# A change to a kernel

A Trainium2 kernel in Tile for eight cores. Each change is traced through the code before it is run; then its result is given, and at the end why.

## The inputs

From the reference program:

~~~python
D_MODEL = 1024
BATCH = 1
SEQ = 512
DEPTH = 2
GRID_W = 64
CTX_LEN = 256
N_MOD = 9
D_FF = 2816
MACARON = 0.5
A_HEADS = 8
QK_NOPE = 64
QK_ROPE = 32
V_DIM = 64
Q_RANK = 384
KV_RANK = 256
A_WIDTH = A_HEADS * V_DIM
ATTN_SCALE = 1.0 / math.sqrt(QK_NOPE + QK_ROPE)
ROPE_BASE = 10000.0
Q_BLOCK = 128
CHUNK = 128
B_GROUPS = 4
B_GROUP_CH = 128
B_WIDTH = B_GROUPS * B_GROUP_CH
OFF_KV = Q_RANK
OFF_KR = Q_RANK + KV_RANK
OFF_B = OFF_KR + QK_ROPE
IN_E = OFF_B + 2 * B_WIDTH
CONV_W = 31
LN_EPS = 1e-5
RMS_EPS = 1e-6
ALPHA = (2 * DEPTH) ** 0.25
BETA = (8 * DEPTH) ** -0.25
N_EVEN = (DEPTH + 1) // 2
N_ODD = DEPTH // 2
kernel_name = "hybrid_mla_gmlp_conformer_dit"
_first_inputs = setup_float32
_narrow_inputs = setup_float32
~~~

## The kernel

This version passes the check below. Parts that the changes do not touch are left out, as marked.

~~~python
import math
import ml_dtypes
import numpy as np
import concourse.bass as bass
from concourse import mybir
BF = mybir.dt.bfloat16
F32 = mybir.dt.float32
F16 = mybir.dt.float16
I32 = mybir.dt.int32
ACT = mybir.ActivationFunctionType
ALU = mybir.AluOpType
AX = mybir.AxisListType
G8 = [list(range(8))]
ALL8 = ("core_a", "core_b", "hbm")
ALPHA = 4.0 ** 0.25
BO = (2, 0, 1)
SCALE = 1.0 / math.sqrt(96.0)
def input_shard_spec():
    return {
        "c": (None, ALL8),
        "c_ctx": (ALL8,),
        "w_mod": (None, ALL8, None),
        "ffn_w2": (None, None, ALL8, None),
        "e_w_s": (None, None, ("core_b", "hbm"), None),
        "e_b_s": (None, None, ("core_b", "hbm")),
        "o_w_dw": (None, None, ALL8),
        "o_b_dw": (None, ALL8),
    }
# ... lines 29 to 46 left out
def kernel(tc, ins, outs):
    nc = tc.nc
    from contextlib import ExitStack
    with ExitStack() as es:
        pool = es.enter_context(tc.sbuf_pool(name="sb", bufs=1))
        psum = es.enter_context(tc.psum_pool(name="ps", bufs=1))
        _build(tc, nc, pool, psum, ins, outs[0])
def _build(tc, nc, pool, psum, ins, out):
    V, S, T = nc.vector, nc.scalar, nc.tensor
    def sb(shape, dt, name, tag=None, bufs=1):
        return pool.tile(shape, dt, name=name, tag=tag or name, bufs=bufs)
    def ps(shape, dt, tag, name=None):
        return psum.tile(shape, dt, name=name or tag, tag=tag, bufs={"gu": 2, "y": 3, "m": 3}[tag])
    def coll(out_ap, in_ap, stream, **kw):
        with tc.collective(replica_groups=G8, shared_outs=[out_ap], sems=1, stream=stream) as cc:
            (r,) = cc.sems
            inc = cc.remote_dma_broadcast_einops(out_ap, in_ap, remote_sem=r, **kw)
            cc.wait_inc(r, inc, acquire=[out_ap])
    rope_np, mask_np = _tables()
    bf = ml_dtypes.bfloat16
    ident_d = nc.inline_tensor(np.eye(128, dtype=np.float32).astype(bf), name="ident_c")
    rope_d = nc.inline_tensor(rope_np, name="rope_c")
    mask_d = nc.inline_tensor(mask_np, name="mask_c")
    def hold(ap):
        V.memset(ap, 0.0)
    cT = sb([128, 2], BF, "cT")
    nc.sync.dma_start(out=cT[:, 0:1], in_=ins["c"][0:1, :].rearrange("o (p f) -> (o p) f", f=1))
    nc.sync.dma_start(out=cT[:, 1:2], in_=ins["c_ctx"][:].rearrange("(p f) -> p f", f=1))
    wm0a = sb([128, 3072], BF, "wm0a")
    for h in range(2):
        nc.sync.dma_start(out=wm0a[:, 1536 * h:1536 * h + 1536], in_=ins["w_mod"][0, :, 1536 * h:1536 * h + 1536])
    ident = sb([128, 128], BF, "ident")
    nc.scalar.dma_start(out=ident[:], in_=ident_d[:])
    stg1 = sb([72, 128], BF, "stg1")
    nc.scalar.dma_start(out=stg1[:], in_=ins["b_mod"][0].rearrange("(k f) -> k f", f=128))
    xs = [sb([128, 2, 1024], BF, f"x{b}", tag="x", bufs=2) for b in range(3)]
    xsrc = [ins["x"][0, 0:256, :], ins["x"][0, 256:512, :], ins["ctx"][0, :, :]]
    def load_x(b):
        nc.sync.dma_start(out=xs[b][:], in_=xsrc[b].rearrange("(j p) d -> p j d", p=128))
    load_x(BO[0])
    stg0 = sb([128, 128], BF, "stg0")
    nc.scalar.dma_start(out=stg0[0:48, :], in_=ins["ln_g"].rearrange("l t (k f) -> (l t k) f", f=128))
    nc.scalar.dma_start(out=stg0[48:96, :], in_=ins["ln_b"].rearrange("l t (k f) -> (l t k) f", f=128))
    nc.scalar.dma_start(out=stg0[96:99, :], in_=ins["e_q_norm"].rearrange("o (k f) -> (o k) f", f=128))
    nc.scalar.dma_start(out=stg0[99:101, :], in_=ins["e_kv_norm"].rearrange("o (k f) -> (o k) f", f=128))
    nc.scalar.dma_start(out=stg0[101:109, :], in_=ins["o_ln_g"].rearrange("o (k f) -> (o k) f", f=128))
    nc.scalar.dma_start(out=stg0[109:117, :], in_=ins["o_ln_b"].rearrange("o (k f) -> (o k) f", f=128))
    nc.scalar.dma_start(out=stg0[117:125, :], in_=ins["o_b_out"].rearrange("o (k f) -> (o k) f", f=128))
    nc.scalar.dma_start(out=stg0[125:126, :], in_=ins["o_b_dw"][:, :])
    pid = nc.sync.partition_id()
    xown = sb([96, 1024], BF, "xown", tag="fo", bufs=2)
    w13 = {}
    w2 = {}
    def alloc_w13(l, f):
        w13[l, f] = sb([128, 8, 2, 352], BF, f"w13_{l}{f}", tag="w13", bufs=2)
    def load_w13(l, f, h):
        for u in range(2):
            nc.sync.dma_start(
                out=w13[l, f][:, 4 * h:4 * h + 4, u, :],
                in_=ins["ffn_w13"][l, f, 512 * h:512 * h + 512, bass.ds(pid * 352 + u * 2816, 352)].rearrange("(k p) c -> p k c", p=128))
    def load_w2(l, f):
        t = sb([128, 3, 1024], BF, f"w2_{l}{f}", tag="w2", bufs=2)
        nc.sync.dma_start(out=t[:, 0:2, :], in_=ins["ffn_w2"][l, f, 0:256, :].rearrange("(c p) d -> p c d", p=128))
        nc.sync.dma_start(out=t[0:96, 2, :], in_=ins["ffn_w2"][l, f, 256:352, :])
        w2[l, f] = t
    alloc_w13(0, 0)
    ones1k = sb([128, 128], BF, "ones1k")
    V.memset(ones1k[:], 1.0 / 1024)
    ones_f = sb([128, 128], F32, "ones_f")
    V.memset(ones_f[:], 1.0)
    ident_h = sb([128, 128], F16, "ident_h")
    V.tensor_copy(ident_h[:], ident[:])
    def transpose_params(stg, n, name):
        p = ps([128, 128], BF, "m")
        T.transpose(p[:, 0:n], stg[0:n, :], ident[0:n, 0:n])
        t = sb([128, n], F32, name)
        V.tensor_copy(t[:], p[:, 0:n])
        return t
    cs32 = sb([128, 2], F32, "cs32")
    S.activation(cs32[:], cT[:], ACT.Silu)
    csil = sb([128, 2, 2], BF, "csil")
    V.tensor_copy(csil[:, 0, :], cs32[:])
    V.tensor_tensor(csil[:, 1, :], cs32[:], csil[:, 0, :], op=ALU.subtract)
    bm0 = transpose_params(stg1, 72, "bm0")
    mods = {}
    def mod_exchange(l, c0, srcs, bm, name, hold_ap=None):
        n = sum(x[1] for x in srcs)
        pm = ps([128, n, 2, 2], F32, "m")
        ci = 0
        for t, cnt in srcs:
            for c in range(cnt):
                T.matmul(pm[:, ci, :, :], lhsT=t[:, c * 128:(c + 1) * 128], rhs=csil[:], start=True, stop=True)
                ci += 1
        part = sb([128, n, 2], F32, "part" + name)
        plo = sb([128, n, 2], F32, "plo" + name, tag="tmp", bufs=3)
        S.copy(plo[:], pm[:, :, 1, :])
        V.tensor_tensor(part[:], pm[:, :, 0, :], plo[:], op=ALU.add)
        rc = sb([128, 8, n, 2], F32, "modrc" + name, tag="modrc")
        if hold_ap is not None:
            hold(hold_ap)
        coll(rc[:], part[:], "mod", repeat="R p c w -> S p R c w")
        m = sb([128, n, 2], F32, "mod" + name)
        V.tensor_reduce(m[:], rc[:].rearrange("p r c w -> p c w r"), axis=AX.X, op=ALU.add)
        V.tensor_tensor(m[:], m[:], bm[:, c0:c0 + n].unsqueeze(2).to_broadcast([128, n, 2]), op=ALU.add)
        for i in range(n // 8):
            mods[l, c0 // 8 + i] = m[:, 8 * i:8 * i + 8, :]
    mod_exchange(0, 0, [(wm0a, 24)], bm0, "0a", hold_ap=w13[0, 0][0:1, 0, 0, 0:1])
    load_w13(0, 0, 0)
    load_w13(0, 0, 1)
    load_w2(0, 0)
    nc.sync.dma_start(out=xown[0:32, :], in_=ins["x"][0, bass.ds(pid * 32, 32), :])
    nc.sync.dma_start(out=xown[32:64, :], in_=ins["x"][0, bass.ds(pid * 32 + 256, 32), :])
    nc.sync.dma_start(out=xown[64:96, :], in_=ins["ctx"][0, bass.ds(pid * 32, 32), :])
    load_x(BO[1])
    wm0b = sb([128, 6144], BF, "wm0b", tag="wout")
    for h in range(4):
        nc.sync.dma_start(out=wm0b[:, 1536 * h:1536 * h + 1536], in_=ins["w_mod"][0, :, 3072 + 1536 * h: 4608 + 1536 * h])
    nc.sync.dma_start(out=stg0[126:127, :], in_=ins["o_b_pw1"][:, bass.ds(pid * 128, 128)])
    nc.sync.dma_start(out=stg0[127:128, :], in_=ins["o_b_pw1"][:, bass.ds(pid * 128 + 1024, 128)])
    load_x(BO[2])
    ropeT = sb([96, 2, 64], F32, "ropeT")
    nc.sync.dma_start(out=ropeT[64:96, :, :], in_=rope_d[bass.ds(pid, 1), :, :, :].rearrange("o p a t -> (o p) a t"))
    maskT = sb([128, 8], F32, "maskT")
    nc.sync.dma_start(out=maskT[:], in_=mask_d[bass.ds(pid, 1), :, :].rearrange("o p r -> (o p) r"))
    wsn = sb([32, 4, 128], BF, "wsn")
    nc.sync.dma_start(out=wsn[:], in_=ins["e_w_s"][0].rearrange("g i j -> i g j"))
    w_qup = sb([128, 3, 768], BF, "w_qup", tag="w_qup")
    w_in = sb([128, 8, 1696], BF, "w_in", tag="wbig")
    w_kvup = sb([128, 2, 1024], BF, "w_kvup")
    sc1 = sb([128, 8, 2], F32, "sc1")
    V.tensor_scalar(sc1[:], mods[0, 1], 1.0, None, op0=ALU.add)
    def load_h0(b):
        h = sb([128, 8, 256], F16, f"h0_{b}", tag=f"hx{b}", bufs=1)
        w = 1 if b == 2 else 0
        for kk in range(2):
            p = ps([128, 4, 256], BF, "y")
            for k in range(4):
                for j in range(2):
                    T.transpose(p[:, k, j * 128:(j + 1) * 128],
                                xs[b][:, j, (kk * 4 + k) * 128:(kk * 4 + k + 1) * 128], ident[:])
            for k in range(4):
                kq = kk * 4 + k
                if k % 2 == 0:
                    V.tensor_scalar(h[:, kq, :], p[:, k, :], sc1[:, kq, w:w + 1], mods[0, 0][:, kq, w:w + 1],
                                    op0=ALU.mult, op1=ALU.add)
                else:
                    S.activation(h[:, kq, :], p[:, k, :], ACT.Identity, bias=mods[0, 0][:, kq, w:w + 1],
                                 scale=sc1[:, kq, w:w + 1])
        return h
    h0 = {BO[0]: load_h0(BO[0])}
    def bc(ap, n):
        return ap.unsqueeze(2).to_broadcast([128, 8, n])
    def rsqrt(v, shape, key):
        y = sb(shape, F32, "rs_y" + key, tag="rs_y" + key, bufs=2)
        t = sb(shape, F32, "rs_t" + key, tag="rs_t" + key, bufs=2)
        V.tensor_scalar(y[:].bitcast(I32), v.bitcast(I32), -0.5, 1597463007.0, op0=ALU.mult, op1=ALU.add)
        for _ in range(2):
            V.tensor_tensor(t[:], y[:], y[:], op=ALU.mult)
            V.scalar_tensor_tensor(t[:], t[:], -0.5, v, op0=ALU.mult, op1=ALU.mult)
            V.scalar_tensor_tensor(y[:], t[:], 1.5, y[:], op0=ALU.add, op1=ALU.mult)
        return y
    def ffn(b, hk, l, f, gates):
        wg, wd = w13[l, f], w2[l, f]
        ms = (128, 128, 96)
        hid = sb([128, 3, 256], F16, "hid", bufs=2)
        for c in range(3):
            m = ms[c]
            gu = ps([128, 2, 256], F32, "gu")
            for u in range(2):
                for k in range(8):
                    T.matmul(gu[0:m, u, :], lhsT=wg[:, k, u, c * 128:c * 128 + m], rhs=hk(k),
                             start=(k == 0), stop=(k == 7))
            sg = sb([128, 256], F32, "sg", bufs=2)
            S.activation(sg[0:m, :], gu[0:m, 0, :], ACT.Silu)
            V.scalar_tensor_tensor(hid[0:m, c, :], sg[0:m, :], 1.0 / 64, gu[0:m, 1, :], op0=ALU.mult, op1=ALU.mult)
        send = sb([128, 8, 8, 32], F16, "send", tag="send", bufs=2)
        ys = {}
        def mm(fe, cs):
            if fe // 2 not in ys:
                ys[fe // 2] = ps([128, 2, 256], F32, "y")
            for c in cs:
                T.matmul(ys[fe // 2][:, fe % 2, :], lhsT=wd[0:ms[c], c, fe * 128:(fe + 1) * 128],
                         rhs=hid[0:ms[c], c, :], start=(c == 0), stop=(c == 2))
        def evac(fe):
            o = send[:, :, fe, :]
            src = ys[fe // 2][:, fe % 2, :].rearrange("p (s i) -> p s i", s=8)
            if fe % 2 == 0:
                S.activation(o, src, ACT.Identity, scale=gates[:, fe:fe + 1])
            else:
                V.tensor_scalar(o, src, gates[:, fe:fe + 1], None, op0=ALU.mult)
        for fe in (0, 2, 4):
            mm(fe, (0, 1))
        for fe in (0, 2, 4):
            mm(fe, (2,))
        for fe in (1, 3, 5):
            mm(fe, (0, 1, 2))
            evac(fe - 1)
            evac(fe)
        for fe in (6, 7):
            mm(fe, (0, 1, 2))
        evac(6)
        evac(7)
        recv = sb([128, 8, 8, 32], F16, f"recv{b}", tag=f"recv{b}", bufs=1)
        coll(recv[:], send[:], f"s{b}", rearrange="R p S k i -> S p R k i")
        return recv
    def rs_sum(b, recv):
        p = ps([128, 8, 32], F32, "m")
        for r in range(8):
            T.matmul(p[:], lhsT=ident[:], rhs=recv[:, r, :, :], start=(r == 0), stop=(r == 7))
        z = sb([128, 8, 32], F32, "z", bufs=2)
        V.scalar_tensor_tensor(z[:], lat[b][:], ALPHA, p[:], op0=ALU.mult, op1=ALU.add)
        return z
    def ln_stats(z, n, key=""):
        zz = sb([128, 8, 2, n], F16, "zz" + key, bufs=2)
        S.activation(zz[:, :, 1, :], z, ACT.Square, scale=1.0 / 32)
        V.tensor_copy(zz[:, :, 0, :], z)
        st = ps([128, 2, n], F32, "m")
        for k in range(8):
            T.matmul(st[:], lhsT=ones1k[:], rhs=zz[:, k, :, :], start=(k == 0), stop=(k == 7))
        ms = sb([128, 2, n], F32, "ms" + key, bufs=2)
        V.tensor_copy(ms[:], st[:])
        v = sb([128, n], F32, "var" + key, bufs=2)
        V.scalar_tensor_tensor(v[:], ms[:, 0, :], -1.0, ms[:, 0, :], op0=ALU.mult, op1=ALU.mult)
        V.scalar_tensor_tensor(v[:], ms[:, 1, :], 1024.0, v[:], op0=ALU.mult, op1=ALU.add)
        V.tensor_scalar(v[:], v[:], 0.0, 1e-5, op0=ALU.max, op1=ALU.add)
        rstd = rsqrt(v[:], [128, n], "l" + key)
        xh = sb([128, 8, n], F32, "xh" + key, bufs=2)
        V.tensor_tensor(xh[:], z, ms[:, 0, :].unsqueeze(1).to_broadcast([128, 8, n]), op=ALU.subtract)
        V.tensor_tensor(xh[:], xh[:], rstd[:].unsqueeze(1).to_broadcast([128, 8, n]), op=ALU.mult)
        return xh
    def affine(o, xh, A, B, n):
        t = sb([128, 8, n], F32, f"aff{n}", bufs=2)
        V.tensor_tensor(t[:], xh[:], bc(A, n), op=ALU.mult)
        V.tensor_tensor(o, t[:], bc(B, n), op=ALU.add)
    def new_lat(b, xh, g, bb):
        t = sb([128, 8, 32], F32, f"lat{b}", tag=f"lat{b}", bufs=1)
        affine(t[:], xh, g, bb, 32)
        lat[b] = t
    def allgather_h(b, h):
        r = sb([128, 8, 8, 32], F16, f"hh{b}", tag=f"hx{b}", bufs=1)
        coll(r[:], h, f"s{b}", repeat="R p k i -> S p R k i")
        return lambda k: r[:, :, k, :]
    PT = None
    def coef(l, i, l2, j, w):
        g = PT[:, (l * 3 + i) * 8:(l * 3 + i) * 8 + 8]
        bb = PT[:, 48 + (l * 3 + i) * 8:48 + (l * 3 + i) * 8 + 8]
        sc, sh = mods[l2, 3 * j + 1][:, :, w], mods[l2, 3 * j][:, :, w]
        nm = f"cf{l}{i}{w}"
        A = sb([128, 8], F32, nm + "A")
        B = sb([128, 8], F32, nm + "B")
        V.scalar_tensor_tensor(A[:], sc, 1.0, g, op0=ALU.add, op1=ALU.mult)
        V.scalar_tensor_tensor(B[:], sc, 1.0, bb, op0=ALU.add, op1=ALU.mult)
        V.tensor_tensor(B[:], B[:], sh, op=ALU.add)
        return A, B
    def gate(l, j, w, wt):
        t = sb([128, 8], F32, f"gate{l}{j}{w}")
        V.tensor_scalar(t[:], mods[l, 3 * j + 2][:, :, w], wt, None, op0=ALU.mult)
        return t
    def lng(l, i):
        o = (l * 3 + i) * 8
        return PT[:, o:o + 8], PT[:, 48 + o:48 + o + 8]
    g00 = [gate(0, 0, 0, 32.0), None, gate(0, 0, 1, 32.0)]
    g00[1] = g00[0]
    rec = [None] * 3
    rec[2] = ffn(2, lambda k: h0[2][:, k, :], 0, 0, g00[2])
    h0[0] = load_h0(0)
    PT = transpose_params(stg0, 128, "PT")
    lat = [None] * 3
    po = ps([128, 8, 96], BF, "m")
    for k in range(8):
        T.transpose(po[:, k, :], xown[:, k * 128:(k + 1) * 128], ident[0:96, 0:96])
    for b in range(3):
        lat[b] = sb([128, 8, 32], F32, f"lat0_{b}", tag=f"lat{b}", bufs=1)
        V.tensor_copy(lat[b][:], po[:, :, b * 32:(b + 1) * 32])
    mod_exchange(0, 24, [(wm0b, 48)], bm0, "0b", hold_ap=w_in[0:1, 0, 0:1])
    for h in range(2):
        nc.sync.dma_start(out=w_in[:, 2 * h:2 * h + 2, :],
                          in_=ins["e_w_in"][0, 256 * h:256 * h + 256, :].rearrange("(k p) c -> p k c", p=128))
    cfl = coef(0, 0, 0, 1, 0)
    cfc = coef(0, 0, 0, 1, 1)
    h1 = sb([128, 2, 8, 64], F16, "h1")
    hc = sb([128, 2, 8, 32], F16, "hc")
    g1 = gate(0, 1, 0, 1.0)
    g02 = gate(0, 2, 0, 32.0)
    def split(hi, lo, src):
        V.tensor_copy(hi, src)
        V.tensor_tensor(lo, src, hi, op=ALU.subtract)
    def post0(b):
        z = rs_sum(b, rec[b])
        xh = ln_stats(z[:], 32)
        if b < 2:
            hf32 = sb([128, 8, 32], F32, "hf32", tag="tmp", bufs=3)
            affine(hf32[:], xh, cfl[0][:], cfl[1][:], 32)
            split(h1[:, 0, :, 32 * b:32 * b + 32], h1[:, 1, :, 32 * b:32 * b + 32], hf32[:])
            new_lat(b, xh, *lng(0, 0))
        else:
            hf32 = sb([128, 8, 32], F32, "hf32", tag="tmp", bufs=3)
            affine(hf32[:], xh, cfc[0][:], cfc[1][:], 32)
            split(hc[:, 0, :, :], hc[:, 1, :, :], hf32[:])
    rec[0] = ffn(0, lambda k: h0[0][:, k, :], 0, 0, g00[0])
    hold(w_in[0:1, 4, 0:1])
    for h in range(2, 4):
        nc.sync.dma_start(out=w_in[:, 2 * h:2 * h + 2, :],
                          in_=ins["e_w_in"][0, 256 * h:256 * h + 256, :].rearrange("(k p) c -> p k c", p=128))
    nc.sync.dma_start(out=w_qup[:], in_=ins["e_w_q_up"][0].rearrange("(k p) c -> p k c", p=128))
    nc.sync.dma_start(out=w_kvup[:], in_=ins["e_w_kv_up"][0].rearrange("(k p) c -> p k c", p=128))
    h0[1] = load_h0(1)
    post0(2)
    rec[1] = ffn(1, lambda k: h0[1][:, k, :], 0, 0, g00[1])
    sgu_g = sb([64, 512], BF, "sgu_g")
    hold(sgu_g[0:1, 0:1])
    nc.sync.dma_start(out=sgu_g[:], in_=ins["e_sgu_g"][0:1, :].to_broadcast([64, 512]))
    sgu_b = sb([64, 512], BF, "sgu_b")
    nc.sync.dma_start(out=sgu_b[:], in_=ins["e_sgu_b"][0:1, :].to_broadcast([64, 512]))
    bsrow = sb([64, 4, 2, 32], BF, "bsrow")
    V.memset(bsrow[:], 0.0)
    for ab in range(2):
        nc.sync.dma_start(out=bsrow[0:1, :, ab, :], in_=ins["e_b_s"][0:1, :, :])
    stg2 = sb([72, 128], BF, "stg2")
    nc.sync.dma_start(out=stg2[:], in_=ins["b_mod"][1].rearrange("(k f) -> k f", f=128))
    stg3 = sb([31, 128], BF, "stg3")
    nc.sync.dma_start(out=stg3[:], in_=ins["o_w_dw"][0])
    w_eo = sb([128, 8, 1024], BF, "w_eo", tag="wout")
    for h in range(4):
        nc.sync.dma_start(out=w_eo[:, 2 * h:2 * h + 2, :],
                          in_=ins["e_w_out"][0, 256 * h:256 * h + 256, :].rearrange("(k p) c -> p k c", p=128))
    post0(0)
    wqs = sb([128, 3, 768], BF, "wqs", tag="modrc")
    wkr = sb([128, 8, 2, 96], BF, "wkr")
    V.memset(wqs[:], 0.0)
    V.memset(wkr[:], 0.0)
    for k in range(3):
        src = w_qup[:, k, :].rearrange("p (h c) -> p h c", h=8)[:, :, 64:96].rearrange("p h (a t) -> p h a t", t=2)
        dst = wqs[:, k, :].rearrange("p (h c) -> p h c", h=8)[:, :, 64:96].rearrange("p h (a t) -> p h a t", t=2)
        for t in range(2):
            V.tensor_copy(dst[:, :, :, t], src[:, :, :, 1 - t])
    V.tensor_copy(wkr[:, :, 0, 64:96], w_in[:, :, 640:672])
    wsrc = w_in[:, :, 640:672].rearrange("p k (a t) -> p k a t", t=2)
    wdst = wkr[:, :, 1, 64:96].rearrange("p k (a t) -> p k a t", t=2)
    for t in range(2):
# ... lines 387 to 394 left out
        for ab in range(2):
# ... lines 396 to 399 left out
    def proj(n, hh, col, chunks, passes=1):
        p = ps([128, chunks, n], F32, "m")
        for c in range(chunks):
            for k in range(8):
                for q in range(passes):
                    T.matmul(p[:, c, :], lhsT=w_in[:, k, col + c * 128:col + (c + 1) * 128], rhs=hh[:, q, k, :],
                             start=(k == 0 and q == 0), stop=(k == 7 and q == passes - 1))
        return p
    def rms(p, chunks, n, gcol, scale, key):
        sq = sb([128, chunks, n], F32, "sq" + key, tag="tmp", bufs=3)
        S.activation(sq[:], p[:], ACT.Square)
        st = ps([128, n], F32, "m")
        for c in range(chunks):
            T.matmul(st[:], lhsT=ones_f[:], rhs=sq[:, c, :], start=(c == 0), stop=(c == chunks - 1))
        v = sb([128, n], F32, "rv" + key)
        V.tensor_scalar(v[:], st[:], scale, 1e-6, op0=ALU.mult, op1=ALU.add)
        r = rsqrt(v[:], [128, n], "r" + key)
        o32 = sb([128, chunks, n], F32, "rf" + key, tag="tmp", bufs=3)
        V.tensor_tensor(o32[:], p[:], r[:].unsqueeze(1).to_broadcast([128, chunks, n]), op=ALU.mult)
        V.tensor_tensor(o32[:], o32[:], PT[:, gcol:gcol + chunks].unsqueeze(2).to_broadcast([128, chunks, n]), op=ALU.mult)
        o = sb([128, 2, chunks, n], F16, "rn" + key)
        split(o[:, 0, :, :], o[:, 1, :, :], o32[:])
        return o
    def kr_proj(n, hh, which):
        p = ps([96, n], F32, "m")
        for k in range(8):
            for q in range(2):
                T.matmul(p[:], lhsT=wkr[:, k, which, :], rhs=hh[:, q, k, :],
                         start=(k == 0 and q == 0), stop=(k == 7 and q == 1))
        return p
    def kv_up(n, ckvn):
        p = ps([128, 8, n], F32, "m")
        for h in range(8):
            for c in range(2):
                for q in range(2):
                    T.matmul(p[:, h, :], lhsT=w_kvup[:, c, h * 128:(h + 1) * 128], rhs=ckvn[:, q, c, :],
                             start=(c == 0 and q == 0), stop=(c == 1 and q == 1))
        return p
    R = slice(64, 96)
    def put_kv(dst, kp, kr, n):
        S.copy(dst[:, :, 0, :], kp[:])
        V.tensor_tensor(dst[0:64, :, 1, :], kp[0:64, :, :], dst[0:64, :, 0, :], op=ALU.subtract)
        krs = sb([96, 2, n], F16, f"krs{n}")
        V.tensor_copy(krs[R, 0, :], kr)
        V.tensor_tensor(krs[R, 1, :], kr, krs[R, 0, :], op=ALU.subtract)
        V.tensor_copy(dst[64:96, :, 1, :], krs[R, 0, :].unsqueeze(1).to_broadcast([32, 8, n]))
        V.tensor_copy(dst[96:128, :, 1, :], krs[R, 1, :].unsqueeze(1).to_broadcast([32, 8, n]))
    ckc = proj(32, hc, 384, 2, 2)
    ckcn = rms(ckc, 2, 32, 99, 1.0 / 256, "kc")
    ckvs = sb([128, 8, 2, 32], F16, "ckvs")
    kpc = kv_up(32, ckcn)
    kc0 = kr_proj(32, hc, 0)
    put_kv(ckvs[:], kpc, kc0[R, :], 32)
    ckvr = sb([128, 8, 2, 32], F16, "ckvr")
    coll(ckvr[:], ckvs[:], "s2", rearrange="R p S a t -> S p R a t")
    post0(1)
    alloc_w13(0, 1)
    hold(w13[0, 1][0:1, 0, 0, 0:1])
    load_w13(0, 1, 0)
    load_w13(0, 1, 1)
    load_w2(0, 1)
    ckv = proj(64, h1, 384, 2, 2)
    ckvn = rms(ckv, 2, 64, 99, 1.0 / 256, "kv")
    cq = proj(64, h1, 0, 3, 2)
    cqn = rms(cq, 3, 64, 96, 1.0 / 384, "q")
    qkv = sb([128, 8, 4, 64], F16, "qkv", tag="send", bufs=2)
    V.memset(qkv[96:128, :, 0:2, :], 0.0)
    kp = kv_up(64, ckvn)
    k0, k1 = kr_proj(64, h1, 0), kr_proj(64, h1, 1)
    kt = sb([96, 2, 64], F32, "kt")
    V.tensor_tensor(kt[R, 0, :], k0[R, :], ropeT[R, 0, :], op=ALU.mult)
    V.tensor_tensor(kt[R, 1, :], k1[R, :], ropeT[R, 1, :], op=ALU.mult)
    V.tensor_tensor(kt[R, 0, :], kt[R, 0, :], kt[R, 1, :], op=ALU.add)
    put_kv(qkv[:, :, 2:4, :], kp, kt[R, 0, :], 64)
    def q_up(w):
        p = ps([96, 8, 64], F32, "m")
        for h in range(8):
            for c in range(3):
                for q in range(2):
                    T.matmul(p[:, h, :], lhsT=w[:, c, h * 96:(h + 1) * 96], rhs=cqn[:, q, c, :],
                             start=(c == 0 and q == 0), stop=(c == 2 and q == 1))
        return p
# ... lines 482 to 485 left out
    V.tensor_tensor(qt[R, 0, :, :], q0[R, :, :], ropeT[R, 0, :].unsqueeze(1).to_broadcast([32, 8, 64]), op=ALU.mult)
    V.tensor_tensor(qt[R, 1, :, :], q1[R, :, :], ropeT[R, 1, :].unsqueeze(1).to_broadcast([32, 8, 64]), op=ALU.mult)
    V.tensor_tensor(qt[R, 0, :, :], qt[R, 0, :, :], qt[R, 1, :, :], op=ALU.add)
    split(qkv[R, :, 0, :], qkv[R, :, 1, :], qt[R, 0, :, :])
    qkvr = sb([128, 8, 4, 64], F16, "qkvr", tag="recv0")
    wm1 = sb([128, 9216], BF, "wm1", tag="wbig")
    coll(qkvr[:], qkv[:], "s0", rearrange="R p S a t -> S p R a t")
    pv = ps([64, 512], F32, "m")
    for k in range(8):
        T.matmul(pv[:], lhsT=h1[:, 0, k, :], rhs=w_in[:, k, 1184:1696], start=(k == 0), stop=(k == 7))
    vg = sb([64, 512], F32, "vg", tag="fo", bufs=2)
    S.activation(vg[:], pv[:], ACT.Gelu)
    pu = proj(64, h1, 672, 4)
    ug = sb([128, 4, 64], F32, "ug")
    S.activation(ug[:], pu[:], ACT.Gelu)
    hold(wm1[0:1, 0:1])
    for h in range(4):
        nc.sync.dma_start(out=wm1[:, 2304 * h:2304 * h + 2304], in_=ins["w_mod"][1, :, 2304 * h: 2304 * (h + 1)])
    bst = sb([64, 6], F32, "bst")
    V.bn_stats(bst[:], vg[:])
    bag = sb([64, 2], F32, "bag")
    V.bn_aggr(bag[:], bst[:])
    vv = sb([64, 1], F32, "vv")
    V.tensor_scalar(vv[:], bag[:, 1:2], 1e-5, None, op0=ALU.add)
    vr = rsqrt(vv[:], [64, 1], "v")
    V.tensor_scalar(vg[:], vg[:], bag[:, 0:1], vr[:], op0=ALU.subtract, op1=ALU.mult)
    V.tensor_tensor(vg[:], vg[:], sgu_g[:], op=ALU.mult)
    vn = sb([64, 512], F16, "vn")
    V.tensor_tensor(vn[:], vg[:], sgu_b[:], op=ALU.add)
    vrv = sb([64, 8, 512], F16, "vrv", tag="vrv")
    coll(vrv[:], vn[:], "s1", repeat="R p c -> S p R c")
    KT = sb([96, 2, 768], F16, "KT", tag="recv2")
    Q = sb([96, 2, 2, 8, 32], F16, "Q", tag="recv1")
    VT = sb([128, 6, 64], F16, "VT")
    vfl = sb([128, 768], F16, "vfl", tag="x", bufs=2)
    def gather_kv(src, c0, n, j0):
        kk = KT[:, :, c0:c0 + 8 * n].rearrange("p a (r t) -> p a r t", r=8)
        V.tensor_copy(vfl[64:128, c0:c0 + 8 * n].rearrange("p (r t) -> p r t", r=8), src[64:128, :, 0, :])
        S.copy(kk[0:64, 0, :, :], src[0:64, :, 0, :])
        V.tensor_copy(kk[0:64, 1, :, :], src[0:64, :, 1, :])
        V.tensor_copy(kk[R, 0, :, :], src[64:96, :, 1, :])
        S.copy(kk[R, 1, :, :], src[96:128, :, 1, :])
        nj = 8 * n // 128
        vtp = ps([128, nj, 64], F16, "m")
        for j in range(nj):
            T.transpose(vtp[:, j, :], vfl[64:128, c0 + 128 * j:c0 + 128 * j + 128], ident_h[64:128, 64:128])
        V.tensor_copy(VT[:, j0:j0 + nj, :], vtp[:])
    qv = qkvr[:].rearrange("p r a (h i) -> p a h r i", h=2)
    for hl in range(2):
        for ab in range(2):
            V.tensor_copy(Q[:, hl, ab, :, :], qv[0:96, hl, ab, :, :])
    gather_kv(qkvr[:, :, 2:4, :], 0, 64, 0)
    gather_kv(ckvr[:], 512, 32, 4)
    mx = sb([128, 4, 3], F32, "mx")
    rs = sb([128, 4, 2], F32, "rs")
    qf = Q[:].rearrange("p l h r i -> p l (h r i)")
    def scores(o, c, k0, k1):
        for i, (ql, kl) in enumerate(((0, 0), (1, 0), (0, 1))):
            T.matmul(o, lhsT=qf[:, ql, c * 128:(c + 1) * 128], rhs=KT[:, kl, k0:k1], start=(i == 0), stop=(i == 2))
    sL, sC = [], []
    for c in range(4):
        sL.append(ps([128, 512], F32, ("y", "y", "gu", "gu")[c]))
        scores(sL[c][:], c, 0, 512)
        V.tensor_reduce(mx[:, c, 0:1], sL[c][:], axis=AX.X, op=ALU.max)
    arec = []
    for hf in range(2):
# ... lines 552 to 575 left out
        asend = sb([64, 8, 32], F16, "asend", bufs=2)
        V.tensor_copy(asend[:].rearrange("p s i -> p (s i)"), po[:])
        ar = sb([64, 8, 32], F16, f"arecv{hf}")
        coll(ar[:], asend[:], f"s{hf}", rearrange="R p S i -> S p R i")
        ac = sb([128, 4, 32], F16, f"acat{hf}")
        for e in range(2):
            V.tensor_copy(ac[64 * e:64 * e + 64, :, :], ar[:].rearrange("p (c e) i -> p e c i", e=2)[:, e, :, :])
        arec.append(ac)
    pg = ps([128, 4, 64], F32, "m")
    for g in range(4):
        T.matmul(pg[:, g, :], lhsT=ones64[:], rhs=bsrow[:, g, :, :], start=True, stop=False)
        for r in range(8):
            T.matmul(pg[:, g, :], lhsT=vrv[:, r, g * 128:(g + 1) * 128], rhs=Wm[:, r, g, :, :],
                     start=False, stop=(r == 7))
    bT = sb([128, 4, 64], F16, "bT")
    V.tensor_tensor(bT[:], ug[:], pg[:], op=ALU.mult)
    bm1 = transpose_params(stg2, 72, "bm1")
    mod_exchange(1, 0, [(wm1, 72)], bm1, "1")
    wdw = transpose_params(stg3, 31, "wdw")
    D = sb([128, 31, 128], BF, "D", tag="vrv")
    cf1 = coef(0, 1, 0, 2, 0)
    hk = [None] * 3
    for hf in range(2):
        py = ps([128, 8, 32], F32, "y")
        for f in range(8):
# ... lines 601 to 603 left out
            for c in range(4):
                T.matmul(py[:, f, :], lhsT=w_eo[:, c, f * 128:(f + 1) * 128], rhs=arec[hf][:, c, :],
                         start=False, stop=(c == 3))
        yg = sb([128, 8, 32], F32, "yg", tag="tmp", bufs=3)
        V.tensor_tensor(yg[:], py[:], bc(g1[:], 32), op=ALU.mult)
        z = sb([128, 8, 32], F32, "z", bufs=2)
        V.scalar_tensor_tensor(z[:], lat[hf][:], ALPHA, yg[:], op0=ALU.mult, op1=ALU.add)
        xh = ln_stats(z[:], 32)
        h = sb([128, 8, 32], F16, "hs", bufs=3)
        affine(h[:], xh, cf1[0][:], cf1[1][:], 32)
        hk[hf] = allgather_h(hf, h[:])
        new_lat(hf, xh, *lng(0, 1))
    alloc_w13(1, 0)
    hold(w13[1, 0][0:1, 0, 0, 0:1])
    load_w13(1, 0, 0)
    load_w13(1, 0, 1)
    rec[0] = ffn(0, hk[0], 0, 1, g02)
    w_pw = sb([128, 8, 2, 128], BF, "w_pw", tag="w_qup")
    hold(w_pw[0:1, 0, 0, 0:1])
    load_w2(1, 0)
    for u in range(2):
        nc.sync.dma_start(out=w_pw[:, :, u, :],
                          in_=ins["o_w_pw1"][0, :, bass.ds(pid * 128 + 1024 * u, 128)].rearrange("(k p) c -> p k c", p=128))
    rec[1] = ffn(1, hk[1], 0, 1, g02)
    cf2 = coef(0, 2, 1, 0, 0)
    g10 = gate(1, 0, 0, 32.0)
    for b in range(2):
        z = rs_sum(b, rec[b])
        xh = ln_stats(z[:], 32)
        h = sb([128, 8, 32], F16, "hs", bufs=3)
        affine(h[:], xh, cf2[0][:], cf2[1][:], 32)
        hk[b] = allgather_h(b, h[:])
        new_lat(b, xh, *lng(0, 2))
        if b == 0:
            w_oo = sb([128, 8, 1024], BF, "w_oo", tag="wout")
            hold(w_oo[0:1, 0, 0:1])
            for q in range(2):
                nc.sync.dma_start(out=w_oo[:, 4 * q:4 * q + 4, :],
                                  in_=ins["o_w_out"][0, 512 * q:512 * q + 512, :].rearrange("(k p) c -> p k c", p=128))
        else:
            alloc_w13(1, 1)
            hold(w13[1, 1][0:1, 0, 0, 0:1])
            load_w13(1, 1, 0)
            load_w13(1, 1, 1)
        rec[b] = ffn(b, hk[b], 1, 0, g10)
    cf3 = coef(1, 0, 1, 1, 0)
    for t in range(31):
        V.tensor_scalar(D[:, t, :], ident[:], wdw[:, t:t + 1], 0.5, op0=ALU.mult, op1=ALU.mult)
    Y = sb([128, 542], F16, "Y")
    V.memset(Y[:, 0:15], 0.0)
    V.memset(Y[:, 527:542], 0.0)
    hb = sb([128, 1], F32, "hb")
    V.tensor_scalar(hb[:], PT[:, 127:128], 0.5, None, op0=ALU.mult)
    csend = sb([128, 8, 2, 32], F16, "csend")
    pc = [None, None]
    for b in range(2):
        z = rs_sum(b, rec[b])
        xh = ln_stats(z[:], 32)
        h = sb([128, 8, 32], F16, "hs", bufs=3)
        affine(h[:], xh, cf3[0][:], cf3[1][:], 32)
        hk[b] = allgather_h(b, h[:])
        new_lat(b, xh, *lng(1, 0))
        if b == 1:
            load_w2(1, 1)
        gu = ps([128, 2, 256], F32, "gu")
        for u in range(2):
            for k in range(8):
                T.matmul(gu[:, u, :], lhsT=w_pw[:, k, u, :], rhs=hk[b](k), start=(k == 0), stop=(k == 7))
        th = sb([128, 256], F32, "th", tag="tmp", bufs=3)
        S.activation(th[:], gu[:, 1, :], ACT.Tanh, bias=hb[:], scale=0.5)
        V.tensor_scalar(th[:], th[:], 1.0, None, op0=ALU.add)
        V.scalar_tensor_tensor(Y[:, 15 + 256 * b:271 + 256 * b], gu[:, 0, :], PT[:, 126:127], th[:], op0=ALU.add, op1=ALU.mult)
        n0, n1 = ((0, 241), (241, 512))[b]
        pc[b] = ps([128, n1 - n0], F32, "y")
        for t in range(31):
            T.matmul(pc[b][:], lhsT=D[:, t, :], rhs=Y[:, n0 + t:n1 + t], start=(t == 0), stop=(t == 30))
    cs = csend[:].rearrange("p s h i -> p h s i")
    V.tensor_scalar(cs[:, 0, 0:7, :], pc[0][:, 0:224].rearrange("p (s i) -> p s i", i=32), PT[:, 125:126], None, op0=ALU.add)
    V.tensor_scalar(csend[:, 7, 0, 0:17], pc[0][:, 224:241], PT[:, 125:126], None, op0=ALU.add)
    V.tensor_scalar(csend[:, 7, 0, 17:32], pc[1][:, 0:15], PT[:, 125:126], None, op0=ALU.add)
    V.tensor_scalar(cs[:, 1, :, :], pc[1][:, 15:271].rearrange("p (s i) -> p s i", i=32), PT[:, 125:126], None, op0=ALU.add)
    crecv = sb([128, 8, 2, 32], F16, "crecv")
    coll(crecv[:], csend[:], "s0", rearrange="R p S h i -> S p R h i")
# ... lines 687 to 691 left out
    for hf in range(2):
# ... lines 693 to 697 left out
        py = ps([128, 8, 32], F32, "y")
# ... lines 699 to 710 left out
        hk[hf] = allgather_h(hf, h[:])
        new_lat(hf, xh, *lng(1, 1))
    for b in range(2):
        rec[b] = ffn(b, hk[b], 1, 1, g12)
# ... lines 715 to 727 left out
~~~

## The check

Each version is built for the chip and then run in the instruction-level simulator with its race detector on. The run must end, and the outputs must be finite and agree with the reference within bounds. A version can fail by a data race, a semaphore race, a deadlock, NaN or inf, wrong values, a read of memory that it has not written, or a refusal by the build. The simulator fills memory that was never written with NaN and refuses most reads of bytes that still belong to an earlier tile. Tile gives a tile its slot at its first write; tiles of one tag take their slots in the order in which the code first writes them, while other ready work may be reordered; a deadlock over slots is found when the kernel is built.

## Change 1, to the kernel above

~~~diff
--- before.py
+++ after.py
@@ -67,8 +67,14 @@
     ident_d = nc.inline_tensor(np.eye(128, dtype=np.float32).astype(bf), name="ident_c")
     rope_d = nc.inline_tensor(rope_np, name="rope_c")
     mask_d = nc.inline_tensor(mask_np, name="mask_c")
-    def hold(ap):
-        V.memset(ap, 0.0)
+    sync_dep = mybir.DependencyInfo(mybir.DependencyClass.Sync, mybir.DependencyReason.DATA)
+    ev = {}
+    def mark(name, ins):
+        ev[name] = ins.ins
+    def load(dst, src, after=None):
+        d = nc.sync.dma_start(out=dst, in_=src)
+        if after is not None:
+            tc.add_manual_dep(d.ins, ev[after].name, sync_dep, reason="load order")
     cT = sb([128, 2], BF, "cT")
     nc.sync.dma_start(out=cT[:, 0:1], in_=ins["c"][0:1, :].rearrange("o (p f) -> (o p) f", f=1))
     nc.sync.dma_start(out=cT[:, 1:2], in_=ins["c_ctx"][:].rearrange("(p f) -> p f", f=1))
@@ -81,8 +87,8 @@
     nc.scalar.dma_start(out=stg1[:], in_=ins["b_mod"][0].rearrange("(k f) -> k f", f=128))
     xs = [sb([128, 2, 1024], BF, f"x{b}", tag="x", bufs=2) for b in range(3)]
     xsrc = [ins["x"][0, 0:256, :], ins["x"][0, 256:512, :], ins["ctx"][0, :, :]]
-    def load_x(b):
-        nc.sync.dma_start(out=xs[b][:], in_=xsrc[b].rearrange("(j p) d -> p j d", p=128))
+    def load_x(b, after=None):
+        load(xs[b][:], xsrc[b].rearrange("(j p) d -> p j d", p=128), after)
     load_x(BO[0])
     stg0 = sb([128, 128], BF, "stg0")
     nc.scalar.dma_start(out=stg0[0:48, :], in_=ins["ln_g"].rearrange("l t (k f) -> (l t k) f", f=128))
@@ -99,15 +105,15 @@
     w2 = {}
     def alloc_w13(l, f):
         w13[l, f] = sb([128, 8, 2, 352], BF, f"w13_{l}{f}", tag="w13", bufs=2)
-    def load_w13(l, f, h):
+    def load_w13(l, f, h, after):
         for u in range(2):
-            nc.sync.dma_start(
-                out=w13[l, f][:, 4 * h:4 * h + 4, u, :],
-                in_=ins["ffn_w13"][l, f, 512 * h:512 * h + 512, bass.ds(pid * 352 + u * 2816, 352)].rearrange("(k p) c -> p k c", p=128))
-    def load_w2(l, f):
+            load(w13[l, f][:, 4 * h:4 * h + 4, u, :],
+                 ins["ffn_w13"][l, f, 512 * h:512 * h + 512, bass.ds(pid * 352 + u * 2816, 352)].rearrange("(k p) c -> p k c", p=128),
+                 after)
+    def load_w2(l, f, after):
         t = sb([128, 3, 1024], BF, f"w2_{l}{f}", tag="w2", bufs=2)
-        nc.sync.dma_start(out=t[:, 0:2, :], in_=ins["ffn_w2"][l, f, 0:256, :].rearrange("(c p) d -> p c d", p=128))
-        nc.sync.dma_start(out=t[0:96, 2, :], in_=ins["ffn_w2"][l, f, 256:352, :])
+        load(t[:, 0:2, :], ins["ffn_w2"][l, f, 0:256, :].rearrange("(c p) d -> p c d", p=128), after)
+        load(t[0:96, 2, :], ins["ffn_w2"][l, f, 256:352, :], after)
         w2[l, f] = t
     alloc_w13(0, 0)
     ones1k = sb([128, 128], BF, "ones1k")
@@ -129,7 +135,7 @@
     V.tensor_tensor(csil[:, 1, :], cs32[:], csil[:, 0, :], op=ALU.subtract)
     bm0 = transpose_params(stg1, 72, "bm0")
     mods = {}
-    def mod_exchange(l, c0, srcs, bm, name, hold_ap=None):
+    def mod_exchange(l, c0, srcs, bm, name):
         n = sum(x[1] for x in srcs)
         pm = ps([128, n, 2, 2], F32, "m")
         ci = 0
@@ -142,34 +148,28 @@
         S.copy(plo[:], pm[:, :, 1, :])
         V.tensor_tensor(part[:], pm[:, :, 0, :], plo[:], op=ALU.add)
         rc = sb([128, 8, n, 2], F32, "modrc" + name, tag="modrc")
-        if hold_ap is not None:
-            hold(hold_ap)
         coll(rc[:], part[:], "mod", repeat="R p c w -> S p R c w")
         m = sb([128, n, 2], F32, "mod" + name)
-        V.tensor_reduce(m[:], rc[:].rearrange("p r c w -> p c w r"), axis=AX.X, op=ALU.add)
+        mark("mod" + name, V.tensor_reduce(m[:], rc[:].rearrange("p r c w -> p c w r"), axis=AX.X, op=ALU.add))
         V.tensor_tensor(m[:], m[:], bm[:, c0:c0 + n].unsqueeze(2).to_broadcast([128, n, 2]), op=ALU.add)
         for i in range(n // 8):
             mods[l, c0 // 8 + i] = m[:, 8 * i:8 * i + 8, :]
-    mod_exchange(0, 0, [(wm0a, 24)], bm0, "0a", hold_ap=w13[0, 0][0:1, 0, 0, 0:1])
-    load_w13(0, 0, 0)
-    load_w13(0, 0, 1)
-    load_w2(0, 0)
-    nc.sync.dma_start(out=xown[0:32, :], in_=ins["x"][0, bass.ds(pid * 32, 32), :])
-    nc.sync.dma_start(out=xown[32:64, :], in_=ins["x"][0, bass.ds(pid * 32 + 256, 32), :])
-    nc.sync.dma_start(out=xown[64:96, :], in_=ins["ctx"][0, bass.ds(pid * 32, 32), :])
-    load_x(BO[1])
+    mod_exchange(0, 0, [(wm0a, 24)], bm0, "0a")
+    load_w13(0, 0, 0, "mod0a")
+    load_w13(0, 0, 1, "mod0a")
+    load_w2(0, 0, "mod0a")
+    load(xown[0:32, :], ins["x"][0, bass.ds(pid * 32, 32), :], "mod0a")
+    load(xown[32:64, :], ins["x"][0, bass.ds(pid * 32 + 256, 32), :], "mod0a")
+    load(xown[64:96, :], ins["ctx"][0, bass.ds(pid * 32, 32), :], "mod0a")
+    load_x(BO[1], "mod0a")
+    load(stg0[126:127, :], ins["o_b_pw1"][:, bass.ds(pid * 128, 128)], "mod0a")
+    load(stg0[127:128, :], ins["o_b_pw1"][:, bass.ds(pid * 128 + 1024, 128)], "mod0a")
     wm0b = sb([128, 6144], BF, "wm0b", tag="wout")
     for h in range(4):
-        nc.sync.dma_start(out=wm0b[:, 1536 * h:1536 * h + 1536], in_=ins["w_mod"][0, :, 3072 + 1536 * h: 4608 + 1536 * h])
-    nc.sync.dma_start(out=stg0[126:127, :], in_=ins["o_b_pw1"][:, bass.ds(pid * 128, 128)])
-    nc.sync.dma_start(out=stg0[127:128, :], in_=ins["o_b_pw1"][:, bass.ds(pid * 128 + 1024, 128)])
-    load_x(BO[2])
+        load(wm0b[:, 1536 * h:1536 * h + 1536], ins["w_mod"][0, :, 3072 + 1536 * h: 4608 + 1536 * h], "mod0a")
     ropeT = sb([96, 2, 64], F32, "ropeT")
-    nc.sync.dma_start(out=ropeT[64:96, :, :], in_=rope_d[bass.ds(pid, 1), :, :, :].rearrange("o p a t -> (o p) a t"))
     maskT = sb([128, 8], F32, "maskT")
-    nc.sync.dma_start(out=maskT[:], in_=mask_d[bass.ds(pid, 1), :, :].rearrange("o p r -> (o p) r"))
     wsn = sb([32, 4, 128], BF, "wsn")
-    nc.sync.dma_start(out=wsn[:], in_=ins["e_w_s"][0].rearrange("g i j -> i g j"))
     w_qup = sb([128, 3, 768], BF, "w_qup", tag="w_qup")
     w_in = sb([128, 8, 1696], BF, "w_in", tag="wbig")
     w_kvup = sb([128, 2, 1024], BF, "w_kvup")
@@ -217,7 +217,9 @@
                     T.matmul(gu[0:m, u, :], lhsT=wg[:, k, u, c * 128:c * 128 + m], rhs=hk(k),
                              start=(k == 0), stop=(k == 7))
             sg = sb([128, 256], F32, "sg", bufs=2)
-            S.activation(sg[0:m, :], gu[0:m, 0, :], ACT.Silu)
+            a = S.activation(sg[0:m, :], gu[0:m, 0, :], ACT.Silu)
+            if c == 0:
+                mark(f"sg{l}{f}{b}", a)
             V.scalar_tensor_tensor(hid[0:m, c, :], sg[0:m, :], 1.0 / 64, gu[0:m, 1, :], op0=ALU.mult, op1=ALU.mult)
         send = sb([128, 8, 8, 32], F16, "send", tag="send", bufs=2)
         ys = {}
@@ -249,12 +251,12 @@
         recv = sb([128, 8, 8, 32], F16, f"recv{b}", tag=f"recv{b}", bufs=1)
         coll(recv[:], send[:], f"s{b}", rearrange="R p S k i -> S p R k i")
         return recv
-    def rs_sum(b, recv):
+    def rs_sum(b, recv, key=""):
         p = ps([128, 8, 32], F32, "m")
         for r in range(8):
             T.matmul(p[:], lhsT=ident[:], rhs=recv[:, r, :, :], start=(r == 0), stop=(r == 7))
         z = sb([128, 8, 32], F32, "z", bufs=2)
-        V.scalar_tensor_tensor(z[:], lat[b][:], ALPHA, p[:], op0=ALU.mult, op1=ALU.add)
+        mark(f"z{key}{b}", V.scalar_tensor_tensor(z[:], lat[b][:], ALPHA, p[:], op0=ALU.mult, op1=ALU.add))
         return z
     def ln_stats(z, n, key=""):
         zz = sb([128, 8, 2, n], F16, "zz" + key, bufs=2)
@@ -318,10 +320,13 @@
     for b in range(3):
         lat[b] = sb([128, 8, 32], F32, f"lat0_{b}", tag=f"lat{b}", bufs=1)
         V.tensor_copy(lat[b][:], po[:, :, b * 32:(b + 1) * 32])
-    mod_exchange(0, 24, [(wm0b, 48)], bm0, "0b", hold_ap=w_in[0:1, 0, 0:1])
+    mod_exchange(0, 24, [(wm0b, 48)], bm0, "0b")
+    load_x(BO[2], "mod0b")
+    load(maskT[:], mask_d[bass.ds(pid, 1), :, :].rearrange("o p r -> (o p) r"), "mod0b")
+    load(wsn[:], ins["e_w_s"][0].rearrange("g i j -> i g j"), "mod0b")
     for h in range(2):
-        nc.sync.dma_start(out=w_in[:, 2 * h:2 * h + 2, :],
-                          in_=ins["e_w_in"][0, 256 * h:256 * h + 256, :].rearrange("(k p) c -> p k c", p=128))
+        load(w_in[:, 2 * h:2 * h + 2, :],
+             ins["e_w_in"][0, 256 * h:256 * h + 256, :].rearrange("(k p) c -> p k c", p=128), "mod0b")
     cfl = coef(0, 0, 0, 1, 0)
     cfc = coef(0, 0, 0, 1, 1)
     h1 = sb([128, 2, 8, 64], F16, "h1")
@@ -332,7 +337,7 @@
         V.tensor_copy(hi, src)
         V.tensor_tensor(lo, src, hi, op=ALU.subtract)
     def post0(b):
-        z = rs_sum(b, rec[b])
+        z = rs_sum(b, rec[b], "0")
         xh = ln_stats(z[:], 32)
         if b < 2:
             hf32 = sb([128, 8, 32], F32, "hf32", tag="tmp", bufs=3)
@@ -344,33 +349,22 @@
             affine(hf32[:], xh, cfc[0][:], cfc[1][:], 32)
             split(hc[:, 0, :, :], hc[:, 1, :, :], hf32[:])
     rec[0] = ffn(0, lambda k: h0[0][:, k, :], 0, 0, g00[0])
-    hold(w_in[0:1, 4, 0:1])
-    for h in range(2, 4):
-        nc.sync.dma_start(out=w_in[:, 2 * h:2 * h + 2, :],
-                          in_=ins["e_w_in"][0, 256 * h:256 * h + 256, :].rearrange("(k p) c -> p k c", p=128))
-    nc.sync.dma_start(out=w_qup[:], in_=ins["e_w_q_up"][0].rearrange("(k p) c -> p k c", p=128))
-    nc.sync.dma_start(out=w_kvup[:], in_=ins["e_w_kv_up"][0].rearrange("(k p) c -> p k c", p=128))
     h0[1] = load_h0(1)
     post0(2)
     rec[1] = ffn(1, lambda k: h0[1][:, k, :], 0, 0, g00[1])
+    post0(0)
+    for h in range(2, 4):
+        load(w_in[:, 2 * h:2 * h + 2, :],
+             ins["e_w_in"][0, 256 * h:256 * h + 256, :].rearrange("(k p) c -> p k c", p=128), "z00")
+    load(w_kvup[:], ins["e_w_kv_up"][0].rearrange("(k p) c -> p k c", p=128), "z00")
+    load(ropeT[64:96, :, :], rope_d[bass.ds(pid, 1), :, :, :].rearrange("o p a t -> (o p) a t"), "z00")
     sgu_g = sb([64, 512], BF, "sgu_g")
-    hold(sgu_g[0:1, 0:1])
-    nc.sync.dma_start(out=sgu_g[:], in_=ins["e_sgu_g"][0:1, :].to_broadcast([64, 512]))
     sgu_b = sb([64, 512], BF, "sgu_b")
-    nc.sync.dma_start(out=sgu_b[:], in_=ins["e_sgu_b"][0:1, :].to_broadcast([64, 512]))
     bsrow = sb([64, 4, 2, 32], BF, "bsrow")
     V.memset(bsrow[:], 0.0)
-    for ab in range(2):
-        nc.sync.dma_start(out=bsrow[0:1, :, ab, :], in_=ins["e_b_s"][0:1, :, :])
     stg2 = sb([72, 128], BF, "stg2")
-    nc.sync.dma_start(out=stg2[:], in_=ins["b_mod"][1].rearrange("(k f) -> k f", f=128))
     stg3 = sb([31, 128], BF, "stg3")
-    nc.sync.dma_start(out=stg3[:], in_=ins["o_w_dw"][0])
     w_eo = sb([128, 8, 1024], BF, "w_eo", tag="wout")
-    for h in range(4):
-        nc.sync.dma_start(out=w_eo[:, 2 * h:2 * h + 2, :],
-                          in_=ins["e_w_out"][0, 256 * h:256 * h + 256, :].rearrange("(k p) c -> p k c", p=128))
-    post0(0)
     wqs = sb([128, 3, 768], BF, "wqs", tag="modrc")
     wkr = sb([128, 8, 2, 96], BF, "wkr")
     V.memset(wqs[:], 0.0)
@@ -453,11 +447,17 @@
     ckvr = sb([128, 8, 2, 32], F16, "ckvr")
     coll(ckvr[:], ckvs[:], "s2", rearrange="R p S a t -> S p R a t")
     post0(1)
+    load(w_qup[:], ins["e_w_q_up"][0].rearrange("(k p) c -> p k c", p=128), "z01")
+    load(sgu_g[:], ins["e_sgu_g"][0:1, :].to_broadcast([64, 512]), "z01")
+    load(sgu_b[:], ins["e_sgu_b"][0:1, :].to_broadcast([64, 512]), "z01")
+    for ab in range(2):
+        load(bsrow[0:1, :, ab, :], ins["e_b_s"][0:1, :, :], "z01")
+    load(stg2[:], ins["b_mod"][1].rearrange("(k f) -> k f", f=128), "z01")
+    load(stg3[:], ins["o_w_dw"][0], "z01")
+    for h in range(4):
+        load(w_eo[:, 2 * h:2 * h + 2, :],
+             ins["e_w_out"][0, 256 * h:256 * h + 256, :].rearrange("(k p) c -> p k c", p=128), "z01")
     alloc_w13(0, 1)
-    hold(w13[0, 1][0:1, 0, 0, 0:1])
-    load_w13(0, 1, 0)
-    load_w13(0, 1, 1)
-    load_w2(0, 1)
     ckv = proj(64, h1, 384, 2, 2)
     ckvn = rms(ckv, 2, 64, 99, 1.0 / 256, "kv")
     cq = proj(64, h1, 0, 3, 2)
@@ -498,9 +498,6 @@
     pu = proj(64, h1, 672, 4)
     ug = sb([128, 4, 64], F32, "ug")
     S.activation(ug[:], pu[:], ACT.Gelu)
-    hold(wm1[0:1, 0:1])
-    for h in range(4):
-        nc.sync.dma_start(out=wm1[:, 2304 * h:2304 * h + 2304], in_=ins["w_mod"][1, :, 2304 * h: 2304 * (h + 1)])
     bst = sb([64, 6], F32, "bst")
     V.bn_stats(bst[:], vg[:])
     bag = sb([64, 2], F32, "bag")
@@ -533,7 +530,9 @@
     qv = qkvr[:].rearrange("p r a (h i) -> p a h r i", h=2)
     for hl in range(2):
         for ab in range(2):
-            V.tensor_copy(Q[:, hl, ab, :, :], qv[0:96, hl, ab, :, :])
+            mark("qkv", V.tensor_copy(Q[:, hl, ab, :, :], qv[0:96, hl, ab, :, :]))
+    for h in range(4):
+        load(wm1[:, 2304 * h:2304 * h + 2304], ins["w_mod"][1, :, 2304 * h: 2304 * (h + 1)], "qkv")
     gather_kv(qkvr[:, :, 2:4, :], 0, 64, 0)
     gather_kv(ckvr[:], 512, 32, 4)
     mx = sb([128, 4, 3], F32, "mx")
@@ -579,8 +578,12 @@
         coll(ar[:], asend[:], f"s{hf}", rearrange="R p S i -> S p R i")
         ac = sb([128, 4, 32], F16, f"acat{hf}")
         for e in range(2):
-            V.tensor_copy(ac[64 * e:64 * e + 64, :, :], ar[:].rearrange("p (c e) i -> p e c i", e=2)[:, e, :, :])
+            mark(f"ac{hf}", V.tensor_copy(ac[64 * e:64 * e + 64, :, :], ar[:].rearrange("p (c e) i -> p e c i", e=2)[:, e, :, :]))
         arec.append(ac)
+        if hf == 0:
+            load_w13(0, 1, 0, "ac0")
+            load_w13(0, 1, 1, "ac0")
+            load_w2(0, 1, "ac0")
     pg = ps([128, 4, 64], F32, "m")
     for g in range(4):
         T.matmul(pg[:, g, :], lhsT=ones64[:], rhs=bsrow[:, g, :, :], start=True, stop=False)
@@ -613,18 +616,16 @@
         affine(h[:], xh, cf1[0][:], cf1[1][:], 32)
         hk[hf] = allgather_h(hf, h[:])
         new_lat(hf, xh, *lng(0, 1))
+    rec[0] = ffn(0, hk[0], 0, 1, g02)
     alloc_w13(1, 0)
-    hold(w13[1, 0][0:1, 0, 0, 0:1])
-    load_w13(1, 0, 0)
-    load_w13(1, 0, 1)
-    rec[0] = ffn(0, hk[0], 0, 1, g02)
+    load_w13(1, 0, 0, "sg010")
+    load_w13(1, 0, 1, "sg010")
+    rec[1] = ffn(1, hk[1], 0, 1, g02)
+    load_w2(1, 0, "sg011")
     w_pw = sb([128, 8, 2, 128], BF, "w_pw", tag="w_qup")
-    hold(w_pw[0:1, 0, 0, 0:1])
-    load_w2(1, 0)
     for u in range(2):
-        nc.sync.dma_start(out=w_pw[:, :, u, :],
-                          in_=ins["o_w_pw1"][0, :, bass.ds(pid * 128 + 1024 * u, 128)].rearrange("(k p) c -> p k c", p=128))
-    rec[1] = ffn(1, hk[1], 0, 1, g02)
+        load(w_pw[:, :, u, :],
+             ins["o_w_pw1"][0, :, bass.ds(pid * 128 + 1024 * u, 128)].rearrange("(k p) c -> p k c", p=128), "sg011")
     cf2 = coef(0, 2, 1, 0, 0)
     g10 = gate(1, 0, 0, 32.0)
     for b in range(2):
@@ -634,18 +635,16 @@
         affine(h[:], xh, cf2[0][:], cf2[1][:], 32)
         hk[b] = allgather_h(b, h[:])
         new_lat(b, xh, *lng(0, 2))
+        rec[b] = ffn(b, hk[b], 1, 0, g10)
         if b == 0:
             w_oo = sb([128, 8, 1024], BF, "w_oo", tag="wout")
-            hold(w_oo[0:1, 0, 0:1])
-            for q in range(2):
-                nc.sync.dma_start(out=w_oo[:, 4 * q:4 * q + 4, :],
-                                  in_=ins["o_w_out"][0, 512 * q:512 * q + 512, :].rearrange("(k p) c -> p k c", p=128))
+            for q in range(4):
+                load(w_oo[:, 2 * q:2 * q + 2, :],
+                     ins["o_w_out"][0, 256 * q:256 * q + 256, :].rearrange("(k p) c -> p k c", p=128), "sg100")
         else:
             alloc_w13(1, 1)
-            hold(w13[1, 1][0:1, 0, 0, 0:1])
-            load_w13(1, 1, 0)
-            load_w13(1, 1, 1)
-        rec[b] = ffn(b, hk[b], 1, 0, g10)
+            load_w13(1, 1, 0, "sg101")
+            load_w13(1, 1, 1, "sg101")
     cf3 = coef(1, 0, 1, 1, 0)
     for t in range(31):
         V.tensor_scalar(D[:, t, :], ident[:], wdw[:, t:t + 1], 0.5, op0=ALU.mult, op1=ALU.mult)
@@ -663,14 +662,14 @@
         affine(h[:], xh, cf3[0][:], cf3[1][:], 32)
         hk[b] = allgather_h(b, h[:])
         new_lat(b, xh, *lng(1, 0))
-        if b == 1:
-            load_w2(1, 1)
         gu = ps([128, 2, 256], F32, "gu")
         for u in range(2):
             for k in range(8):
                 T.matmul(gu[:, u, :], lhsT=w_pw[:, k, u, :], rhs=hk[b](k), start=(k == 0), stop=(k == 7))
         th = sb([128, 256], F32, "th", tag="tmp", bufs=3)
-        S.activation(th[:], gu[:, 1, :], ACT.Tanh, bias=hb[:], scale=0.5)
+        mark(f"th{b}", S.activation(th[:], gu[:, 1, :], ACT.Tanh, bias=hb[:], scale=0.5))
+        if b == 1:
+            load_w2(1, 1, "th1")
         V.tensor_scalar(th[:], th[:], 1.0, None, op0=ALU.add)
         V.scalar_tensor_tensor(Y[:, 15 + 256 * b:271 + 256 * b], gu[:, 0, :], PT[:, 126:127], th[:], op0=ALU.add, op1=ALU.mult)
         n0, n1 = ((0, 241), (241, 512))[b]
~~~

### Trace

1. Hunks, in order.
- `hold` (a memset) goes. `mark`, `load` and `ev` come: a load on `nc.sync` plus a Sync edge naming a marked instruction.
- `load_x`, `load_w13` and `load_w2` take `after` (tags x, w13, w2, two slots each).
- `mod_exchange` loses `hold_ap` and marks its `tensor_reduce`.
- The first loads hang on `mod0a`. The stg0 rows go before wm0b. The loads of ropeT, maskT, wsn and `xs[1]` leave this place.
- `ffn` marks sg at c == 0. `rs_sum` marks z with a key.
- After `mod0b`: `xs[1]`, maskT, wsn and the first half of w_in.
- `post0(0)` moves up. Then, on `z00`: the second half of w_in, w_kvup, ropeT.
- After `post0(1)`, on `z01`: w_qup, sgu_g, sgu_b, bsrow, stg2, stg3, w_eo. The w13/w2 (0,1) loads leave.
- wm1 loads move after the Q copies, on `qkv`.
- w13/w2 (0,1) load inside the attention loop, at hf == 0, on `ac0`.
- w13 (1,0), w2 (1,0), w_pw, w_oo, w13 (1,1) and w2 (1,1) come after the marked sg or th. w_oo is cut in four.

2. Keys of `ev`. Is every `after` name marked before its use? `"mod" + name` gives mod0a and mod0b; each exchange is called before the loads that name it. `f"z{key}{b}"` with key "0" gives z02, z00, z01 in the order post0(2), post0(0), post0(1); plain `rs_sum` calls give z0 and z1, so nothing collides. `f"sg{l}{f}{b}"` gives sg010, sg011, sg100, sg101, each after its `ffn`. "qkv" is rewritten four times and the last copy stands. ac0 and th1 precede their loads. No KeyError arises.

3. Edge direction. `tc.add_manual_dep(d.ins, ev[after].name, sync_dep, ...)` passes the load object and the name of the earlier instruction, so the reading "load waits for marker" fits the helper's intent. In program order each marker precedes its load, so that reading adds no backward edge. The Trainium skill does not say more about this builder call.

4. Tag x. First writes: `xs[2]` (load_x(2)), `xs[0]` on mod0a, `xs[1]` on mod0b. The third needs the slot of `xs[2]`, whose readers are the transposes of `load_h0(2)`, traced before. `load_h0(1)` reads `xs[1]` after its load. vfl comes later. No wait leads back from mod0b to `xs[1]`: the matmuls of its exchange read wm0b and csil, not `xs[1]`.

5. Tags w13 and w2. w13 first writes run (0,0), (0,1), (1,0), (1,1). (1,0) takes the slot of (0,0), last read by `ffn(1,...,0,0)`; (1,1) takes that of (0,1), last read by `ffn(1, hk[1], 0, 1)`, traced before it. w2 runs the same sequence, with (1,1) after th1. Each load precedes its ffn: (0,1) at hf == 0 before `ffn(0, hk[0], 0, 1, g02)`, (1,0) before the layer 1 loop, (1,1) before the last ffn loop. These close.

6. Tags wout and wbig. wout: wm0b, then w_eo on z01 after the mod0b matmuls, then w_oo after the py matmuls that read w_eo. wbig: w_in, then wm1 after `pv` and `pu` in program order. wm1 is read by `mod_exchange(1, ...)` later. The removed `hold(wm1...)` was a first write only; the DMAs cover all 9216 columns, 4 * 2304.

7. Who writes each moved buffer before its first printed read?
- w_in: first half on mod0b, second half on z00. The first printed readers are `V.tensor_copy(wkr[:, :, 0, 64:96], w_in[:, :, 640:672])` and later `proj`. All eight k chunks are loaded by then.
- w_kvup: loaded on z00, first read by `kv_up(32, ckcn)`. Closed.
- ropeT rows 64:96: loaded on z00, read at `kt`. Closed.
- bsrow: memset, then DMA on z01, and the printed read is in the `pg` matmuls. Closed.
- sgu_g, sgu_b, stg2, stg3, w_eo: read after the attention projections or later. Closed.
- maskT, wsn: loaded on mod0b; their readers lie in left-out lines near 387 to 399, after that point.
- w_qup: the load now stands after `post0(1)`. This one needs its readers listed.

8. Readers of w_qup. After `post0(0)` and the memsets of wqs and wkr, the unchanged lines run:
`for k in range(3):` / `src = w_qup[:, k, :].rearrange(...)[:, :, 64:96]...` / `V.tensor_copy(dst[:, :, :, t], src[:, :, :, 1 - t])`.
They swap the rope pairs of w_qup into wqs: six copies, k = 0, 1, 2 and t = 0, 1. Did this block move too? The z00 hunk takes old line 344 (33 lines) to new 349 (22 lines), leaving the offset at 349 + 22 - (344 + 33) = -6. The next hunk goes from 453 to 447, also -6. Nothing between was altered, so the copies stay before `ckc = proj(...)`, while `load(w_qup[:], ..., "z01")` comes after `post0(1)`.

9. Can another write supply these bytes? Before the change, `nc.sync.dma_start(out=w_qup[:], ...)` followed `rec[0] = ffn(...)`, before the copies. That line is removed. The z00 loads name w_in, w_kvup and ropeT only; the first block merely calls `sb` for w_qup. No other printed write to w_qup exists, and w_pw of the same tag comes much later. The left-out lines 387 to 394 follow the k loop, so they cannot write it first either.

10. Can the scheduler put the DMA before the copies? Dependencies follow traced order: copy reads w_qup, DMA writes it later, so this is a write-after-read edge and the DMA is held behind the copies. The copy at k = 0, t = 0 therefore reads a tile that has no first write and thus no slot. Whether this is caught while scheduling, or in the simulator as unwritten bytes (NaN), the substance is the same: a read of never-written memory. Were it let through, NaN would enter wqs columns 64:96 of each head and reach the rotated half of q.

11. Remaining places. Splitting w_oo into four covers k 0:8. bsrow partition 0 is written by memset first and the DMA later, ordered by the tile. xown, tag fo, is read by the `po` transposes before vg is written. stg0 rows 126 and 127 are loaded before `transpose_params(stg0, 128, "PT")`. No second fault appears.

12. Weighing: the w_qup read before its only load holds on every schedule, because program order itself carries it. A build that reports it as a slot problem is the main alternative label. The forecast is a read of memory that was never written.

Verdict before the run: it reads memory that it has not written, or goes out of bounds (chance of passing: 3 in 100).

### Result

The version read memory that it had not written, or went out of bounds.

~~~text
concourse.bass_interp.WorkerFailure: Worker process crashed during simulation: 1 (exit code 1), 2 (exit code 1), 3 (exit code 1), 4 (exit code 1), 5 (exit code 1), 6 (exit code 1), 8 (exit code 1)
Worker 1 raised RuntimeError: Attempt to read data for sbuf tensor w_qup_201 (id: 31) accessed memory that's uninitialized
(The other workers' errors are in this exception's `raised`, and on stderr.)
~~~

## Why change 1 failed

Another version passed the same check. Against the failing version:

~~~diff
--- before.py
+++ after.py
@@ -327,6 +327,7 @@
     for h in range(2):
         load(w_in[:, 2 * h:2 * h + 2, :],
              ins["e_w_in"][0, 256 * h:256 * h + 256, :].rearrange("(k p) c -> p k c", p=128), "mod0b")
+    load(w_qup[:], ins["e_w_q_up"][0].rearrange("(k p) c -> p k c", p=128), "mod0b")
     cfl = coef(0, 0, 0, 1, 0)
     cfc = coef(0, 0, 0, 1, 1)
     h1 = sb([128, 2, 8, 64], F16, "h1")
@@ -447,7 +448,6 @@
     ckvr = sb([128, 8, 2, 32], F16, "ckvr")
     coll(ckvr[:], ckvs[:], "s2", rearrange="R p S a t -> S p R a t")
     post0(1)
-    load(w_qup[:], ins["e_w_q_up"][0].rearrange("(k p) c -> p k c", p=128), "z01")
     load(sgu_g[:], ins["e_sgu_g"][0:1, :].to_broadcast([64, 512]), "z01")
     load(sgu_b[:], ins["e_sgu_b"][0:1, :].to_broadcast([64, 512]), "z01")
     for ab in range(2):
~~~

The message names `w_qup`, read while uninitialized. The change removes `nc.sync.dma_start(out=w_qup[:], ...)`, which stood after `rec[0] = ffn(...)`, and puts the only remaining load, `load(w_qup[:], ..., "z01")`, after `post0(1)`. The unchanged loop between the two places still runs `src = w_qup[:, k, :]...` and `V.tensor_copy(dst[:, :, :, t], src[:, :, :, 1 - t])`, six copies into `wqs`. No printed line writes `w_qup` before them.

Tile takes dependencies from traced order, so the load becomes a later write that waits for these reads instead of feeding them. The copies therefore meet memory that was never written, which the check fills with NaN and refuses to read. The rule comes from the code's order and the check's text; the message confirms the tile. Which of the six copies raised it is not named, likely the first.

The repair puts the `w_qup` load on `mod0b`, ahead of the copies, and drops the `z01` one. Reads then follow the write and wait for it, so this is a cure.

A chip would be harmed: `wqs` would be built from whatever those bytes held, giving wrong swapped rope columns for the second `q_up` product (not run).

The trace in hindsight. Steps 8 to 10 decided it: the offset count of -6 at both hunks shows the copy loop stayed, and the only load of `w_qup` follows it. Recounted, 349 + 22 - (344 + 33) = -6 and 447 - 453 = -6. Step 10 left open where the read would be caught; the result settles it: the build passed and the simulator stopped on the read. Step 3's reading of the edge direction rested on the helper's intent; the passing version, which keeps those edges, supports it. Step 7 placed the readers of `maskT` and `wsn` in left-out lines, and the passing version keeps those loads unchanged. That the second `q_up` uses `wqs` rests partly on left-out lines.

To carry over. When a change moves a load later in a Tile kernel, list every read of that tile between the old place and the new, including small preparation copies in lines the diff does not show, because a read traced before the load will not wait for it.
